# A change to a kernel

A Trainium2 kernel in raw Bass. Each change is traced through the code before it is run; then its result is given, and at the end why.

## The inputs

From the reference program:

~~~python
D_MODEL = 2048
BATCH = 1
SEQ = 256
DEPTH = 1
DEC_BATCH = 8
DEC_SEQ = 1
PAST_LEN = 2048
PAGE_SIZE = 128
N_HEADS = 8
HEAD_DIM = 64
V_DIM = 2 * HEAD_DIM
ATTN_QK_WIDTH = N_HEADS * 2 * HEAD_DIM
ATTN_V_WIDTH = N_HEADS * V_DIM
SSM_WIDTH = D_MODEL // 2
SSM_GROUP = 16
N_GROUPS = SSM_WIDTH // SSM_GROUP
STATE_DIM = 64
D_FF = 5504
CONV_W = 3
NUM_BUCKETS = 32
MAX_EXACT = NUM_BUCKETS // 2
MAX_DISTANCE = 128
Q_BLOCK = 128
LN_EPS = 1e-5
NEG_INF = -1e30
Q_END = ATTN_QK_WIDTH
K_END = 2 * ATTN_QK_WIDTH
V_END = K_END + ATTN_V_WIDTH
U_END = V_END + SSM_WIDTH
GA_END = U_END + D_MODEL
IN_WIDTH = GA_END + D_MODEL
kernel_name = 'diffattn_s5_gated_convffn_deepnorm_step'
~~~

The reference program's inputs, by name, type and shape:

~~~text
x_prompt: float32 [1, 256, 2048]
x_sample: float32 [8, 1, 2048]
cache_k: float32 [1, 160, 128, 8, 2, 64]
cache_v: float32 [1, 160, 128, 8, 128]
state_ssm_re: float32 [1, 8, 64, 64]
state_ssm_im: float32 [1, 8, 64, 64]
state_conv: float32 [1, 8, 2, 11008]
page_table: int32 [8, 16]
rel_bias: float32 [32, 8]
w_in: float32 [1, 2048, 8192]
lambda_q1: float32 [1, 64]
lambda_k1: float32 [1, 64]
lambda_q2: float32 [1, 64]
lambda_k2: float32 [1, 64]
subln_g: float32 [1, 128]
ssm_a_re: float32 [1, 64, 64]
ssm_a_im: float32 [1, 64, 64]
ssm_log_dt: float32 [1, 64]
ssm_b_re: float32 [1, 64, 64, 16]
ssm_b_im: float32 [1, 64, 64, 16]
ssm_c_re: float32 [1, 64, 16, 64]
ssm_c_im: float32 [1, 64, 16, 64]
ssm_d: float32 [1, 1024]
w_glu: float32 [1, 1024, 1024]
w_proj_attn: float32 [1, 1024, 2048]
w_proj_ssm: float32 [1, 1024, 2048]
w_out: float32 [1, 2048, 2048]
ln1_g: float32 [1, 2048]
ln1_b: float32 [1, 2048]
w_up: float32 [1, 2048, 11008]
conv_w: float32 [1, 3, 11008]
conv_b: float32 [1, 11008]
w_down: float32 [1, 5504, 2048]
ln2_g: float32 [1, 2048]
ln2_b: float32 [1, 2048]
~~~

## The kernel

This version passes the check below. Parts that the changes do not touch are left out, as marked.

~~~python
from contextlib import ExitStack
import numpy as np
import concourse.bass as bass
from concourse import mybir
ALU = mybir.AluOpType
ACT = mybir.ActivationFunctionType
AX = mybir.AxisListType
F32 = mybir.dt.float32
I32 = mybir.dt.int32
F32R = mybir.dt.float32r
P = 128
D = 2048
T = 256
B = 8
N = T + B
# ... lines 16 to 22 left out
S = 64
# ... lines 24 to 64 left out
def wait(eng, sem, value):
    if isinstance(value, int) and value <= 0:
        return
    eng.wait_ge(sem, value)
# ... lines 69 to 71 left out
    def did(self, ins):
        ins.then_inc(self.sem, 1)
        self.n += 1
        return self.n
    def wait(self, n=None):
        wait(self.eng, self.sem, self.base + (self.n if n is None else n))
# ... lines 78 to 116 left out
PROJ, OUT = PROJ0 + KT, PROJ0 + 2 * KT
UP = OUT + 2 * FT
LN_BASE = (KT, 2 * KT + 2 * FT)
SPLIT_UP, SPLIT_DOWN = OUT - PROJ0, UP - PROJ0
def build(nc, a, out, scratch):
    with ExitStack() as ctx:
# ... lines 123 to 134 left out
        ones = sb("ones", P)
# ... lines 136 to 151 left out
        NW = N + 2
        gy_hi, gy_lo = overlay(("skip_x_and_hidden", KT * N + 6 * N), ("scaled_sums_hi", KT * NW), ("scaled_sums_lo", KT * NW))
# ... lines 154 to 169 left out
        BIAS = 23936
        bias = [work[:, BIAS + 256 * j:BIAS + 256 * (j + 1)] for j in range(2)]
# ... lines 172 to 177 left out
        o_rows, times, q_rows, xf = cut(256), cut(T), cut(P), cut(2 * PAIRS)
        cut = cutter(work, 21760, 23936)
        score = [cut(288) for _ in range(2)] + [work[:, 12384:12672]]
        s_sb, ax0, sums, w_new = cut(768), cut(512), cut(256), cut(64)
        qk_new, qk_smp = work[:, 19584:19648], work[:, 19648:19712]
        cut = cutter(work, 26048, 26936)
        v_t, v_rows, k_rows = [cut(T), work[:, BIAS + 1536:BIAS + 1792]], cut(T), cut(T)
        cut = cutter(work, 39384, 41496)
        tab = [cut(768) for _ in range(2)]
        p_diff_t = cut(384)
        cut = cutter(work, 41496, 42000)
        bias_pg, new_sc, v_smp = cut(256), cut(P), cut(64)
        cut = cutter(late_par, 0, 1784)
        rot, x_st, scan_par = cut(512), [cut(512) for _ in range(2)], cut(7 * PAIRS)
        cut = cutter(work, 4224, 12672)
        c_rows, b_work, b_pad, x0_rows, toep_rows, x0, lam_prod, whole, ax_tmp = (
            cut(2 * HT * P), cut(2048), cut(2048), cut(512), cut(384), cut(512), cut(P), cut(P), cut(512))
        whole = whole.bitcast(I32)
        s5_rows = yg
        x_rows = work[:, 15488:15488 + 3 * D].rearrange("p (c d) -> p c d", c=3)
        table = k_pages[0:NB + 1, 0:OH_COLS]
        xs_new, u_mask, y_mask = work[:, 19712:20224], work[:, 20224:20480], work[:, 20480:20736]
        xf_rows, xs_rows, kvs_rows = work[:, 20736:20992], work[:, 20992:21504], work[:, 21504:21760]
        gelu_t = work[:, 26936:29048]
        sq_prompt = work[:, 23936:25984]
        state_rows, par_rows, ln_rows = (work[:, 35288:37336], work[:, 37336:37848], work[:, 37848:38360])
        sq_sample, root_sample = times[:, 0:64], times[:, 64:128]
        mask4, signs, bias_nw = small[:, 320:324], small[:, 352:368], small[:, 432:496]
        bank = [ctx.enter_context(nc.psum_tensor(f"bank{i}", [P, 512], F32)) for i in range(8)]
        def chunk_weight(g, k, m):
            first = g % SLOTS * KT * P + (k * len(CHUNKS[g][0]) + m) * P
            return ring[:, first:first + P]
        def slot3(j, k0, k1):
            return ring[:, (j * KT + k0) * P:(j * KT + k1) * P].rearrange("p (k m) -> p k m", m=P)
        def rounded(t, k, width=N):
            return t[:, k * width:(k + 1) * width].bitcast(F32R)
        def weight(t, m, k):
            return rounded(t, (m % 2) * KT + k, P)
        def xtile(k):
            return xt[:, k * N:(k + 1) * N]
        def page(ring4, n):
            return ring4[:, n % 4 * KW:(n % 4 + 1) * KW]
        def key_page(n):
            j = n % K_PLACES
            return k_more if j == 4 else k_pages[:, j * KW:(j + 1) * KW]
        def half_page(n):
            return key_page(n // 2)[:, n % 2 * KW // 2:(n % 2 + 1) * KW // 2]
        def head_of(t, h, width=N):
            return t[:, h * N:h * N + width]
        x3 = xt.rearrange("p (k n) -> p k n", n=N)
        att3 = att.rearrange("p (h n) -> p h n", h=H)
        k_all3 = k_all.rearrange("p (h n) -> p h n", h=H)
        u3 = yg.rearrange("p (t n) -> p t n", t=HT)
        MT = mats.rearrange("p (t c) -> p t c", t=HT)
        fcut = cutter(late, 0, 2144)
        acc = [fcut(N) for _ in range(4)]
        th = [fcut(N) for _ in range(2)]
        up10 = fcut(2 * 10 * UP_PAIRS)
        up_rows = fcut(P)[0:2 * 10 * UP_PAIRS]
        lcut = cutter(work, 23936, 26048)
        one = [lcut(N) for _ in range(7)]
        std_sb, sum_y, sum_sq, mean_y, mean_sq = zip(one[:5], (acc[0], acc[1], acc[2], th[1], acc[3]))
        sq_y = one[5:7], [acc[3], th[0]]
# ... lines 241 to 246 stand in the diff
        y_packed = work[:, 34232:34360]
        std_packed = work[:, 34360:34360 + 4 * B]
        new_stats, stats = norm_stats[:, 0:P], norm_stats[:, N:2 * N]
        Y_CHUNKS = [(0, 0, 2), (0, 1, 3), (0, 2, 4), (1, 0, 1), (0, 3, 0), (1, 1, 7), (2, None, 6), (1, 2, 2), (1, 3, 3)]
        def sems(*names):
            return [sem(n) for n in names]
        wh_ready, wh_used, wl_ready, hn_ready = sems("weights_hi_ready", "weights_hi_used", "weights_lo_ready",
                                                     "h_unsplit_ready")
        ring_in = sems(*(f"weights_in{j}" for j in range(SLOTS)))
        k_in = sems(*(f"k_in{j}" for j in range(K_PLACES)))
        v_in = sems(*(f"v_in{j}" for j in range(4)))
        qb_in = sems("q_broadcast_in0", "q_broadcast_in1")
        xs_in, tab_in, par_in, lam_in, st_in = sems("x_in", "table_in", "params_in", "lambda_in", "state_in")
        rows_in, b_in, c_in, x0_in, page_in = sems("scan_rows_in", "b_in", "c_in", "x0_in", "pages_in")
        toep_out, q_out = sems("toeplitz_out", "q_rows_out")
        toep_in = sems("toeplitz_in0", "toeplitz_in1")
        k_stored, v_stored, out_stored, upr_stored, y_stored = sems(
            "k_stored", "v_stored", "out_stored", "up_rows_stored", "y_stored")
        rel_ready, const_ready, mt_zero, bpad_zero, times_ready = sems(
            "rel_ready", "constants_ready", "matrices_zeroed", "b_padding_zeroed", "times_ready")
        tr, tr_used = sems("setup_transposed", "setup_copied")
        x_piece = sems(*(f"x_piece_in{j}" for j in range(4)))
        x_act, x_dve = sems("x_copied_by_act", "x_copied_by_dve")
        s5_tr, s5_used, s5_act, s5_dve = sems("s5_transposed", "s5_copied", "s5_act_steps", "s5_dve_steps")
        lam_exp, acc_zero = sems("lambda_exp", "pv_sums_zeroed")
        pool_c, dve_c, act_c = sems("pool_chain", "dve_chain", "act_chain")
        slot_done, z_read, zv_read = sems("m_tiles_done", "m_tiles_read_by_act", "m_tiles_read_by_dve")
        mail, mail_read = sems("mail_ready", "mail_read")
        sc_half, sc_done, sc_read, exp_done, pd_ready = sems("scores_half_done", "scores_done", "scores_read", "exp_done", "p_diff_ready")
        tv_ready, tf_ready, tab_ready, b_done, xs_ready, c_done, xf_read, y_ready = sems(
            "turns_ready", "fractions_ready", "rotation_ready", "bu_done", "states_ready", "y_sums_done",
            "final_states_read", "y_ready")
        um_ready, bs_done, xn_ready, cs_done, cs_read, ys_ready = sems(
            "masked_u_ready", "sample_bu_done", "sample_states_ready", "sample_y_done", "sample_y_read", "sample_y_ready")
        qk_ready, smp_ready = sems("new_products_ready", "sample_columns_ready")
        kq_ready, k_free = sems("kq_ready", "k_pages_reduced")
        smax_ready, gmax_ready, ssub_ready, sexp_ready, lsum_ready, v_used = sems(
            "page_max_ready", "global_max_ready", "shifted_ready", "sample_exp_ready", "page_sum_ready", "v_pages_used")
        w_ready, o_copied = sems("map_weights_ready", "sample_pv_copied")
        gelu_act, gelu_dve = sems("gelu_act", "gelu_dve")
        sq_ready, ms_done, root_ready, att_ready, glu_t, ssm_ready, merged_ready, r_ready = sems(
            "squares_ready", "mean_squares", "roots_ready", "att_ready", "glu_tanh", "ssm_ready", "merged_ready",
            "residual_ready")
        late_tr, late_read = sems("late_params_transposed", "late_params_copied")
        first_mean, shifted, sq_done, sq_used, sum_ready, first_centred = sems(
            "first_tile_mean", "shifted_tiles", "shifted_squares", "squares_added", "sum_ready",
            "first_tiles_centred")
# ... lines 294 to 301 stand in the diff
            "statistics_rounded", "statistics_ready", "deviations_transposed")
        packed, stats_zero, new_ready = sems("sample_columns_packed", "sample_statistics_zeroed", "sample_statistics_ready")
        upt_done, upt_read, yt_done, yt_act, yt_dve = sems(
            "up_rows_transposed", "up_rows_copied", "y_transposed", "y_copied_by_act", "y_copied_by_dve")
        block = ctx.enter_context(nc.Block())
        def weights_of(what):
            kind, i = what
            if kind == "glu":
                return w_glu, i * P
            return w_in, {"q": 0, "k": SW, "v": 2 * SW, "u": 3 * SW, "g": 4 * SW}[kind] + i * P
        def load_weights(eng, g):
            group, c = CHUNKS[g]
            w, col = weights_of(group[0])
            width, rows, j = P * len(group), KT * P // len(group), g % SLOTS
            eng.dma_start(ring[:, j * KT * P:(j + 1) * KT * P].rearrange("p (k m) -> p k m", m=width),
                          w[c * rows:(c + 1) * rows, col:col + width].rearrange("(k p) m -> p k m", p=P)
                          ).then_inc(ring_in[j], 16)
        @block.sync
        def _(sp):
            def load_slot(n, j, *parts, split=False):
                if split:
                    sp.wait_ge(wl_ready, n - SLOTS - PROJ0 + 1)
                else:
                    sp.wait_ge(slot_done, FREED_BY[len(CHUNKS) - SLOTS + j] + 1)
                k0 = 0
                for w, rows, col in parts:
                    src = w[0:rows, bass.ds(col, P)].rearrange("(k p) m -> p k m", p=P)
                    sp.dma_start(slot3(j, k0, k0 + rows // P), src).then_inc(ring_in[j], 16)
                    k0 += rows // P
            def load_x(j):
                cols = slice(j * 4 * P, (j + 1) * 4 * P)
                sp.dma_start(x_rows[:, 0:2, cols], a["x_prompt"][0].rearrange("(c p) d -> p c d", p=P)[:, :, cols]
                             ).then_inc(x_piece[j], 16)
            load_x(0)
            sp.dma_start(x_rows[0:B, 2, :], a["x_sample"].rearrange("b o d -> (b o) d")).then_inc(xs_in, 16)
            load_x(1)
            load_weights(sp, 0)
            load_x(2)
            load_x(3)
            load_weights(sp, 1)
            for n, name in enumerate(("ssm_a_re", "ssm_a_im")):
                sp.dma_start(s5_rows[0:PAIRS, n * P:(n + 1) * P],
                             a[name][0].rearrange("(q g) s -> q (g s)", g=2)).then_inc(rows_in, 16)
            sp.dma_start(small[0:PAIRS, 0:2],
                         a["ssm_log_dt"].rearrange("o (q g) -> (o q) g", g=2)).then_inc(rows_in, 16)
            sp.dma_start(table, a["buckets"]).then_inc(tab_in, 16)
            sp.wait_ge(rel_ready, 1)
            sp.dma_start(small[0:NB, 32:32 + H], a["rel_bias"]).then_inc(tab_in, 16)
            sp.dma_start(page_no[0:1, :], a["page_table"].rearrange("(o b) g -> o (b g)", o=1)).then_inc(page_in, 16)
            load_weights(sp, 2)
            load_weights(sp, 3)
            for n, name in enumerate(("ssm_c_re", "ssm_c_im")):
                rows = c_rows[:, n * 1024:(n + 1) * 1024].rearrange("p (t e s) -> p t e s", t=HT, e=2)
                src = a[name][0].rearrange("(t g) c s -> (g c) t s", t=HT)
                for e in range(2):
                    sp.dma_start(rows[:, :, e, :], src).then_inc(c_in, 16)
            for n, name in enumerate(("ssm_b_re", "ssm_b_im")):
                sp.dma_start(b_work[:, n * 512:(n + 1) * 512].rearrange("p (q c) -> p q c", c=C),
                             a[name][0].rearrange("(q g) s c -> (g s) q c", g=2)).then_inc(b_in, 16)
            for r, name in enumerate(("state_ssm_re", "state_ssm_im")):
                for h in range(2):
                    sp.dma_start(x0_rows[:, (2 * r + h) * P:(2 * r + h + 1) * P],
                                 a[name][0, 4 * h:4 * h + 4].rearrange("b (q g) s -> (b q) (g s)", g=2)
# ... lines 365 to 375 left out
            def load_bias(h):
                wait(sp, sc_read, 2 * (h - 1))
                sp.dma_start(bias[h % 2], bass.AP(scratch.tensor, TOEP_AT + 384 * h, [[1, P], [1, 256]])
# ... lines 379 to 486 left out
            def load_up(i, pairs):
                for q in range(pairs):
                    for v in range(2):
                        load_slot(OUT + 12 * i + 2 * q + v, (2 * q + v) % SLOTS,
# ... lines 491 to 533 left out
        def _(pool):
# ... lines 535 to 540 left out
            for tensor, value in ((ones[:, :], 1.0), (mean_w[:, :], 1.0 / D), (v_mean_w[:, :], 1.0 / P),
# ... lines 542 to 585 left out
            def centre(k):
                if k < KT:
                    centred[k] = ch.did(pool.tensor_tensor(xtile(k), xtile(k), mean_y[0], ALU.add))
            def divide(k):
# ... lines 590 to 593 left out
                pool.tensor_tensor(xtile(k), xtile(k), std_sb[0], ALU.mult).then_inc(norm_ready, 1)
# ... lines 595 to 600 left out
            pool.wait_ge(gy_ready, KT + 1)
            centre(4)
            centre(5)
            pool.wait_ge(rstd_ready, 1)
# ... lines 605 to 621 left out
            pool.tensor_copy(std_packed.rearrange("p (g b) -> p g b", g=4), std_sb[1][:, T:N].unsqueeze(1).to_broadcast([P, 4, B])
# ... lines 623 to 628 left out
        def _(pe):
# ... lines 630 to 633 left out
            for _ in range(WARM):
                pe.matmul(bank[7][:, 0:P], ones[:, :], ones[:, :], start=True, stop=True)
# ... lines 636 to 664 left out
            def z_group(group, at={}):
                n, tiles = SLOT[group[0]], y_tiles if group[0][0] == "glu" else x_tiles
                per, step, done = KT // len(group), len(tiles) // 4, 0
                for c in range(len(tiles) // per):
                    g = CHUNK[group[0], c]
                    pe.wait_ge(ring_in[g % SLOTS], 16 * (g // SLOTS + 1))
                    for m in range(len(group)):
                        if c == 0:
                            wait(pe, z_read, n + m - 1)
                        for k in range(c * per, (c + 1) * per):
                            last = pe.matmul(bank[(n + m) % 2][:, 0:N], chunk_weight(g, k - c * per, m), tiles[k],
                                             start=(k == 0), stop=(k == len(tiles) - 1))
                            if k == len(tiles) - 1:
                                last.then_inc(slot_done, 1)
# ... lines 679 to 805 left out
            def global_max(b):
                post(("max", b))
                pe.wait_ge(gmax_ready, b + 1)
                pe.matmul(bank[2][:, 0:16], ones[0:16, :], small[0:16, 528:544], start=True, stop=True).then_inc(mail, 1)
            def denominators(b):
                post(("sums", b))
                pe.wait_ge(lsum_ready, b + 1)
                pe.matmul(bank[2][:, 0:32], ones[:, :], score[b % 3][:, 256:288], start=True, stop=True).then_inc(mail, 1)
# ... lines 814 to 842 left out
            def new_scores():
                post(("new_scores", 0))
                pe.wait_ge(qk_ready, 1)
                for j in range(2):
                    rows = slice(64 * j, 64 * j + 64)
                    last = pe.matmul(bank[2 + 2 * j][:, 0:64], ones[rows, :], qk_new[rows, :], start=True, stop=True)
# ... lines 849 to 973 left out
            def products(m, off, sums, width=N, between=None):
# ... lines 975 to 989 left out
                last.then_inc(slot_done, 1)
# ... lines 991 to 1009 left out
            def statistics(ln):
                pe.wait_ge(sum_ready, ln + 1)
                pe.matmul(bank[7][:, 0:N], mean_w[:, :], sum_y[ln], start=True, stop=False)
# ... lines 1013 to 1017 left out
                pe.matmul(bank[5][:, 0:N], mean_w[:, :], sq_y[ln][1], start=False, stop=True).then_inc(var_done, 1)
# ... lines 1019 to 1030 left out
            gy_parts = [[rounded(t, k, NW) for k in range(KT)] for t in (gy_hi, gy_lo)]
            for t in range(2 * UP_PAIRS):
                pe.wait_ge(zv_read, 2 * KT + max(0, t - 3) - (t == 0))
                products(SPLIT_UP + t, t, [(bank[t % 4], 0, *gy_parts, True, True,
                                            (lambda k: (gy_ready, k + 2)) if t == 0 else None)],
                         NW, (lambda: statistics(0)) if t == 0 else None)
# ... lines 1037 to 1086 left out
            for c in range(2):
                transpose(bank[5][:, c * P:(c + 1) * P], std_sb[1][:, c * P:(c + 1) * P])
# ... lines 1089 to 1098 left out
        def _(act):
            ch = Chain(act, act_c)
            def copy(dst, src, scale=1.0):
                return act.activation(dst, src, ACT.Copy, scale=scale)
            def row(k):
                return s5_rows[0:PAIRS, k * P:(k + 1) * P]
            for k in range(1, KT, 2):
                act.wait_ge(tr, k + 1)
                copy(xtile(k), bank[(2, 3, 6, 7)[k % 4]][:, 0:N]).then_inc(x_act, 1)
# ... lines 1108 to 1113 left out
            act.activation(row(6), row(10), ACT.Sin, scale=TWO_PI_DOWN).then_inc(s5_act, 1)
            act.activation(row(7), row(5), ACT.Sin, scale=-TWO_PI_DOWN, bias=small[0:PAIRS, 4:5]).then_inc(s5_act, 1)
            def evict(what):
# ... lines 1117 to 1119 left out
                act.wait_ge(slot_done, n + 1)
                if kind == "q":
                    copy(head_of(att, i), src).then_inc(z_read, 1)
                elif kind == "k":
                    copy(head_of(k_all, i), src).then_inc(z_read, 1)
                elif kind == "u":
                    copy(head_of(yg, i), src).then_inc(z_read, 1)
                elif kind == "v":
                    wait(act, mail, MAIL["v_rows", i - 2] + 1 if i > 1 else 0)
                    copy(v_smp[:, 8 * i:8 * i + 8], src[:, T:N])
                    copy(v_t[i % 2], src[:, 0:T]).then_inc(z_read, 1)
                elif kind == "g":
                    act.activation(gate[:, i * N:(i + 1) * N], src, ACT.Tanh, scale=0.5).then_inc(z_read, 1)
                else:
                    act.activation(glu[:, i * N:(i + 1) * N], src, ACT.Tanh, scale=0.25).then_inc(z_read, 1)
# ... lines 1135 to 1143 left out
            def setup_copy(n, dst, src):
                act.wait_ge(tr, KT + n + 1)
                copy(dst, src).then_inc(tr_used, 1)
            def turns(n):
# ... lines 1148 to 1150 left out
                act.activation(tab[n % 2][:, 0:256], times, ACT.Identity, scale=scan_par[:, PAIRS + n:PAIRS + n + 1]
                               ).then_inc(tv_ready, 1)
            def rotation(n):
# ... lines 1154 to 1156 left out
                ch.did(act.activation(neg_sin, sin, ACT.Sin, scale=-TWO_PI_DOWN))
                ch.wait()
                act.activation(cos, cos, ACT.Sin, scale=-TWO_PI_DOWN, bias=small[:, 4:5])
                act.activation(sin, sin, ACT.Sin, scale=TWO_PI_DOWN).then_inc(tab_ready, 1)
            def final_states(n):
                act.wait_ge(xs_ready, n + 1)
                copy(xf.rearrange("p (r q) -> p r q", r=2)[:, :, n],
                     x_st[n % 2].rearrange("p (r n) -> p r n", r=2)[:, :, T - 1]).then_inc(xf_read, 1)
            def exps(h, blk):
                act.wait_ge(sc_read, 2 * h + (1 if blk else 2))
                first, width = (0, T) if blk else (512, P)
                for j in range(2):
                    k = 2 * (1 - blk) + j
                    cols = s_sb[:, first + j * width:first + (j + 1) * width]
                    last = act.activation(cols, cols, ACT.Exp, bias=small[:, 420 + k:421 + k],
# ... lines 1172 to 1176 left out
            def key_rows(h):
                take(("k_rows", h))
                wait(act, k_stored, 16 * h)
                copy(k_rows, bank[2][:, 0:T]).then_inc(mail_read, 1)
            def value_rows(h):
                take(("v_rows", h))
                wait(act, v_stored, 16 * h)
                copy(v_rows, bank[2][:, 0:T]).then_inc(mail_read, 1)
            def p_diff_copy(h):
                take(("p_diff", h))
                copy(p_diff_t, bank[2][:, 0:384]).then_inc(mail_read, 1)
            def attention(h):
                take(("attention", h))
                copy(head_of(att, h, T), bank[2][:, 0:T]).then_inc(mail_read, 1)
            def sums_copy(b):
                take(("sums", b))
                copy(sums[:, 32 * b:32 * b + 32], bank[2][:, 0:32]).then_inc(mail_read, 1)
            def combined(b):
                take(("combine", b))
                copy(att3[:, :, T + b].rearrange("p (g e) -> p e g", e=2),
                     bank[2][:, 0:8].rearrange("p (e g) -> p e g", e=2)).then_inc(mail_read, 1)
            def copy_sums(b):
                act.wait_ge(v_used, PAGES * (b + 1))
                wait(act, mail, MAIL["combine", b - 1] + 1 if b else 0)
                copy(o_rows, bank[5][:, 0:2 * P]).then_inc(o_copied, 1)
# ... lines 1202 to 1205 left out
            for first, end in ((0, PAGES - 1), (PAGES - 1, PAGES)):
                far = bank[5][:, (first > 0) * H:(first > 0) * H + H]
                last = copy(bias_pg[:, first * 16:end * 16].rearrange("p (g h j) -> p g h j", h=H, j=2),
# ... lines 1209 to 1219 left out
            copy(qk_smp.rearrange("p (h b) -> p h b", h=H), att3[:, :, T:N]).then_inc(smp_ready, 1)
# ... lines 1221 to 1224 left out
            copy(q_rows[0:64, :], bank[2][0:64, 0:P], HD ** -0.5).then_inc(mail_read, 1)
# ... lines 1226 to 1247 left out
            copy(qk_smp.rearrange("p (h b) -> p h b", h=H), k_all3[:, :, T:N]).then_inc(smp_ready, 1)
# ... lines 1249 to 1251 left out
            for j in range(2):
                last = copy(new_sc.rearrange("p (b h j) -> p j h b", h=H, j=2)[:, j],
# ... lines 1254 to 1308 left out
            act.activation(gelu_t, gelu_t, ACT.Tanh, scale=0.7978845608028654).then_inc(gelu_act, 1)
# ... lines 1310 to 1327 left out
            for c, at in enumerate((3, 4, 6, 7)):
                act.wait_ge(ms_done, c + 1)
                act.activation(sq_prompt[:, c * 512:(c + 1) * 512], bank[at][:, :], ACT.Sqrt,
                               bias=small[:, 5:6]).then_inc(root_ready, 1)
# ... lines 1332 to 1334 left out
            for n, at in enumerate((4, 6, 7)):
                act.wait_ge(late_tr, n + 1)
                copy(conv_state[:, 10 * FT * n:10 * FT * (n + 1)], bank[at][:, 0:10 * FT])
            act.wait_ge(late_tr, 4)
            copy(late_par[:, 2 * FT * 2 * B:2 * FT * (2 * B + 4) + 4 * KT], bank[3][:, 0:8 * FT + 4 * KT])
            copy(conv_state[:, 30 * FT:32 * FT], bank[3][:, 8 * FT + 4 * KT:10 * FT + 4 * KT]).then_inc(late_read, 1)
            take(("kv_sample", 0))
            copy(kvs_rows[0:64, :], bank[2][0:64, 0:T]).then_inc(mail_read, 1)
# ... lines 1343 to 1346 left out
            act.activation(root_sample, bank[5][:, 0:H * B], ACT.Sqrt, bias=small[:, 5:6]).then_inc(root_ready, 1)
            take(("prompt_states", 0))
            copy(xf_rows[0:PAIRS, :], bank[2][0:PAIRS, 0:2 * P]).then_inc(mail_read, 1)
            evict(("g", 30))
            take(("sample_states", 0))
            copy(xs_rows, bank[2][:, :]).then_inc(mail_read, 1)
            def high(g, off, branch=False, k_tiles=KT):
                g, j = g + off // SLOTS, off % SLOTS
                base = 16 * (len(CHUNKS) // SLOTS)
                act.wait_ge(ring_in[j], (g + 1) * 32 + base if branch else (g + 1) * 16 + base + 16 * 4)
                wait(act, wh_used, 4 * g + j - 1)
                wait(act, wl_ready, 4 * g + j - 1)
                act.activation(w_hi[:, (j % 2) * KT * P:(j % 2) * KT * P + k_tiles * P].bitcast(F32R),
                               slot3(j, 0, k_tiles).rearrange("p k m -> p (k m)"), ACT.Copy).then_inc(wh_ready, 1)
            high(0, 0, True)
            evict(("g", 31))
            high(0, 1, True)
            def square(ln, n):
                act.wait_ge(*((zv_read, LN_BASE[ln] + n + 1) if n > 1 else (shifted, 2 * ln + n + 1)))
                wait(act, sq_used, (KT - 2) * ln + max(1, n - 2) if n > 1 else 0)
                act.activation(sq_y[ln][n % 2], xtile(n), ACT.Square).then_inc(sq_done, 1)
            def scaled_sum(n):
                act.wait_ge(gy_ready, 1)
                act.activation(gy_hi[:, n * NW:n * NW + N].bitcast(F32R), xtile(n), ACT.Identity, scale=ln_par[:, n:n + 1],
                               bias=zero).then_inc(gh_ready, 1)
            def deviation(ln):
                act.wait_ge(mean_done, ln + 1)
                act.wait_ge(sq_used, (KT - 2) * (ln + 1))
                act.activation(mean_sq[ln], bank[7][:, 0:N], ACT.Square).then_inc(msq_ready, 1)
                if ln:
                    scaled_y(KT - 1)
                    copy(stats[0:64].bitcast(F32R), bank[7][0:64, 0:N], -1.0).then_inc(stats_hi, 1)
                else:
                    copy(mean_y[ln], bank[7][:, 0:N], -1.0).then_inc(mean_copied, 1)
                act.wait_ge(var_ready, ln + 1)
                act.activation(std_sb[ln], std_sb[ln], ACT.Sqrt, bias=small[:, 6:7]).then_inc(std_ready, 1)
            def scaled(dst, ln, k):
                return act.activation(dst, xtile(k), ACT.Identity, scale=ln_par[:, 32 * ln + k:32 * ln + k + 1],
                                      bias=ln_par[:, 32 * ln + 16 + k:32 * ln + 17 + k])
            for j in range(2, 4):
                high(0, j, True)
            with act.Fori(1, 4) as g:
                for j in range(4):
                    high(g, j, True)
            for n in range(KT + 2):
                high(4 + n // 4, n % 4)
                for t in range(KT):
                    if n == max(1, t) + 2:
                        square(0, t)
                        scaled_sum(t)
            deviation(0)
            h_read = []
            def normalised(k):
                if k < KT:
                    act.wait_ge(norm_ready, k + 1)
                    wait(act, h_ready, k - 3)
                    h_read.append(ch.did(scaled(h_tmp[k % 4], 0, k)))
                if k:
                    ch.wait(h_read[k - 1])
                    scaled(h_hi[:, (k - 1) * N:k * N].bitcast(F32R), 0, k - 1).then_inc(hn_ready, 1)
            def par(w, tile):
                return conv_par[:, bass.ds(w * 2 * FT + tile, 1)]
            def up_rows_copy(i, pairs):
                act.wait_ge(upt_done, i + 1)
                wait(act, upr_stored, 64 * i)
                copy(up_rows[0:20 * pairs], bank[4][0:20 * pairs, 0:P]).then_inc(upt_read, 1)
            first_tails = up10.rearrange("p (v r q) -> p v r q", v=2, q=UP_PAIRS)
            for t in range(2 * UP_PAIRS):
                q, v = t // 2, t % 2
                if v == 0:
                    wait(act, hid_ready, q - 1)
# ... lines 1418 to 1429 stand in the diff
                    normalised(2 * (t - 2) + 1)
                if v:
                    act.wait_ge(tap_done, 2 * q + 1)
                    act.activation(th[q % 2], acc[2 * (q % 2)], ACT.Tanh, scale=0.5).then_inc(th_ready, 1)
            def up(i, pairs):
                tails = up10[:, 0:20 * pairs].rearrange("p (v r q) -> p v r q", v=2, q=pairs)
                for q in range(pairs):
                    wait(act, hid_ready, UP_PAIRS * i + q - 1)
                    for v in range(2):
                        t = 2 * q + v
                        tile = UP_PAIRS * i + q + v * FT
                        high(3 * i + 8, t + 2)
                        act.wait_ge(slot_done, OUT + 12 * i + t + 1)
                        act.activation(acc[t % 4], bank[t % 4][:, 0:N], ACT.Identity, scale=par(2, tile), bias=par(3, tile))
                        if t == 0:
                            wait(act, upt_done, i)
                        copy(tails[:, v, :, q], bank[t % 4][:, T - 2:N]).then_inc(tap0, 1)
                    if q == 0:
                        up_rows_copy(i - 1, UP_PAIRS)
                    act.wait_ge(tap_done, 12 * i + 2 * q + 1)
                    act.activation(th[q % 2], acc[2 * (q % 2)], ACT.Tanh, scale=0.5).then_inc(th_ready, 1)
            with act.Fori(1, FT // UP_PAIRS) as i:
                up(i, UP_PAIRS)
            up(FT // UP_PAIRS, 1)
            up_rows_copy(FT // UP_PAIRS, 1)
            first = SPLIT_DOWN // 4
            def high_down(i, o):
                k0, k1 = DOWN_PARTS[o % 3]
                high(3 * i + first, SPLIT_DOWN % 4 + o, k_tiles=k1 - k0)
            def scaled_y(n):
                act.activation(xtile(n), xtile(n), ACT.Identity, scale=ln_par[:, 32 + n:33 + n], bias=zero
                               ).then_inc(yg_ready, 1)
            def split_rows():
                act.wait_ge(rows_in2, 8 * 16)
                for g in range(4):
                    copy(gb_rows[g], raw_rows[g])
                    act.activation(raw_rows[g], raw_rows[g], ACT.Identity, scale=row_marks[:, 1:2], bias=zero
                                   ).then_inc(rows_hi, 1)
            act.activation(small[:, 588:589], small[:, 6:7], ACT.Sqrt)
            for o in range(2, 3 * KT):
                high_down(0, o)
                for n in range(KT - 1):
                    if o == 3 * max(1, n) + 4:
                        square(1, n)
                        if n == 2:
                            scaled_y(0)
                        if n > 1:
                            scaled_y(n - 1)
                        if n == 11:
                            split_rows()
            act.wait_ge(sum_ready, 2)
            scaled_y(KT - 2)
            square(1, KT - 1)
            deviation(1)
            act.wait_ge(std_ready, 2)
            copy(stats[64:P].bitcast(F32R), std_sb[1][64:P]).then_inc(stats_hi, 1)
            act.wait_ge(rstd_ready, 2)
            for n in range(0, len(Y_CHUNKS), 2):
                c, _, b = Y_CHUNKS[n]
                act.wait_ge(yt_done, n + 1)
                rows = slice(0, P if c < 2 else 4 * B)
                act.activation(big[rows, 512 * n:512 * n + 512], bank[b][rows, :], ACT.Identity, scale=rstd_cols[rows, c:c + 1],
                               bias=zero[rows]).then_inc(yt_act, 1)
        @block.vector
        def _(dve):
# ... lines 1495 to 1497 left out
            def link(ins):
                ch.did(ins)
                ch.wait()
# ... lines 1501 to 1816 left out
            def low(m, off, k_tiles=KT):
                dve.wait_ge(wh_ready, m + 1)
                dve.wait_ge(slot_done, PROJ0 + m - 1)
# ... lines 1820 to 1822 left out
            def merge(i):
                for j in range(4):
# ... lines 1825 to 1828 left out
                    dve.wait_ge(slot_done, PROJ0 + n + 1)
# ... lines 1830 to 1833 left out
                    ch.wait(n1)
                    dve.wait_ge(zv_read, n + 1)
                    link(dve.scalar_tensor_tensor(one, two, 0.25, one, ALU.mult, ALU.add))
                    if j == 0:
                        dve.wait_ge(out_stored, 9 * 16)
                    link(dve.tensor_copy(m_hi[:, bass.ds(n * N, N)].bitcast(F32R), one))
                    dve.tensor_tensor(m_lo[:, bass.ds(n * N, N)].bitcast(F32R), one, m_hi[:, bass.ds(n * N, N)],
                                      ALU.subtract).then_inc(merged_ready, 1)
            low(0, 0)
            merge(0)
            with dve.Fori(1, 4) as i:
                ch.enter(i, 1, 12)
                merge(i)
            ch.leave(3)
            def add_square(ln, n):
                dve.wait_ge(sq_used, (KT - 2) * ln + n - 1)
                dve.wait_ge(sq_done, KT * ln + n + 1)
                dve.tensor_tensor(sum_sq[ln], sum_sq[ln], sq_y[ln][n % 2], ALU.add).then_inc(sq_used, 1)
            def low_sum(n):
                dve.wait_ge(gh_ready, n + 1)
                dve.scalar_tensor_tensor(gy_lo[:, n * NW:n * NW + N].bitcast(F32R), xtile(n), ln_par[:, n:n + 1],
                                         gy_hi[:, n * NW:n * NW + N], ALU.mult, ALU.subtract).then_inc(gy_ready, 1)
            def add_tile(ln, n, count):
                tile, c = xtile(n), bank[6][:, 0:N]
                old = h_hi[:, n * N:(n + 1) * N] if ln else tile
                if n > 1:
                    link(dve.scalar_tensor_tensor(tile, old, 2 * ALPHA, c, ALU.mult, ALU.subtract))
                else:
                    link(dve.tensor_scalar(tile, old, 2 * ALPHA, None, ALU.mult))
                if ln:
                    link(dve.scalar_tensor_tensor(tile, h_lo[:, n * N:(n + 1) * N], 2 * ALPHA, tile, ALU.mult, ALU.add))
                if n == 2:
                    dve.wait_ge(sq_done, KT * ln + 2)
                    dve.tensor_tensor(sum_sq[ln], sq_y[ln][0], sq_y[ln][1], ALU.add).then_inc(sq_used, 1)
                    if not ln:
                        low_sum(0)
                        low_sum(1)
                elif n > 2:
                    add_square(ln, n - 1)
                    if not ln:
                        low_sum(n - 1)
                dve.wait_ge(slot_done, count)
                dve.tensor_tensor(tile, tile, bank[n % 2][:, 0:N], ALU.add).then_inc(zv_read, 1)
                dve.wait_ge(zv_read, LN_BASE[ln] + n + 1)
                if n == 1:
                    dve.wait_ge(first_mean, ln + 1)
                    for k in range(2):
                        dve.tensor_tensor(xtile(k), xtile(k), c, ALU.subtract).then_inc(shifted, 1)
                    dve.wait_ge(shifted, 2 * ln + 2)
                    link(dve.tensor_tensor(sum_y[ln], xtile(0), xtile(1), ALU.add))
                elif 1 < n < KT - 2:
                    link(dve.tensor_tensor(sum_y[ln], sum_y[ln], tile, ALU.add))
                elif n == KT - 2:
                    dve.tensor_tensor(sum_y[ln], sum_y[ln], tile, ALU.add).then_inc(sum_ready, 1)
            def deviation(ln):
                dve.wait_ge(var_done, ln + 1)
                dve.wait_ge(msq_ready, ln + 1)
                dve.tensor_tensor(std_sb[ln], bank[5][:, 0:N], mean_sq[ln], ALU.subtract).then_inc(var_ready, 1)
                if not ln:
                    dve.wait_ge(mean_copied, 1)
                    first = x3[:, 0:4, :]
                    dve.tensor_tensor(first, first, mean_y[0].unsqueeze(1).to_broadcast([P, 4, N]), ALU.add
                                      ).then_inc(first_centred, 1)
# ... lines 1897 to 1902 stand in the diff
            link(dve.tensor_reduce(row_marks, ident[:, :].rearrange("p (a b) -> p b a", b=32)[:, 0:2, :], AX.X, ALU.add))
            ch.did(dve.tensor_tensor(row_sign, row_marks[:, 0:1], row_marks[:, 1:2], ALU.subtract))
            link(dve.tensor_copy(gy_cols[0].bitcast(F32R), ln1))
            dve.tensor_tensor(gy_cols[1].bitcast(F32R), ln1, gy_cols[0], ALU.subtract).then_inc(gy_ready, 1)
            for n in range(KT):
                low(KT + n + 1, n + 1)
                add_tile(0, n, PROJ + n + 1)
            low_sum(KT - 1)
            low(SPLIT_UP + 1, 1)
            deviation(0)
            state3 = conv_state.rearrange("p (b i t) -> p t b i", b=B, i=2)
            def taps(i, t, tile):
                y, ps = acc[t % 4], bank[t % 4]
                def par(w):
                    return conv_par[:, bass.ds(w * 2 * FT + tile, 1)]
                def old(i):
                    return state3[:, bass.ds(tile, 1), :, i].rearrange("p o b -> p (o b)")
                dve.wait_ge(tap0, 12 * i + t + 1)
                n1 = ch.did(dve.scalar_tensor_tensor(y[:, 1:T], ps[:, 0:T - 1], par(1), y[:, 1:T], ALU.mult, ALU.add))
                n2 = ch.did(dve.scalar_tensor_tensor(y[:, T:N], old(1), par(1), y[:, T:N], ALU.mult, ALU.add))
                ch.wait(n1)
                dve.scalar_tensor_tensor(y[:, 2:T], ps[:, 0:T - 2], par(0), y[:, 2:T], ALU.mult, ALU.add
                                         ).then_inc(zv_read, 1)
                ch.wait(n2)
                dve.scalar_tensor_tensor(y[:, T:N], old(0), par(0), y[:, T:N], ALU.mult, ALU.add
                                         ).then_inc(tap_done, 1)
            def hidden_pair(i, q):
                dve.wait_ge(th_ready, UP_PAIRS * i + q + 1)
                link(dve.scalar_tensor_tensor(th[q % 2], th[q % 2], 1.0, acc[2 * (q % 2)], ALU.add, ALU.mult))
                dve.wait_ge(tap_done, 12 * i + 2 * q + 2)
                hidden = bass.ds((UP_PAIRS * i + q) * N, N)
                link(dve.tensor_tensor(th[q % 2], th[q % 2], acc[2 * (q % 2) + 1], ALU.mult))
                link(dve.tensor_copy(hid_hi[:, hidden].bitcast(F32R), th[q % 2]))
                dve.tensor_tensor(hid_lo[:, hidden].bitcast(F32R), th[q % 2], hid_hi[:, hidden], ALU.subtract
                                  ).then_inc(hid_ready, 1)
            low(SPLIT_UP + 2, 2)
            dve.wait_ge(mean_copied, 1)
# ... lines 1940 to 1947 stand in the diff
                if t % 2:
                    hidden_pair(0, t // 2)
            def up(i, pairs):
                for q in range(pairs):
                    for v in range(2):
                        low(SPLIT_UP + 12 * i + 2 * q + v + 1, 2 * q + v + 1)
                        taps(i, 2 * q + v, UP_PAIRS * i + q + v * FT)
                    hidden_pair(i, q)
            with dve.Fori(1, FT // UP_PAIRS) as i:
                ch.enter(i, 1, 7 * UP_PAIRS)
                up(i, UP_PAIRS)
            ch.leave(FT // UP_PAIRS - 1)
            up(FT // UP_PAIRS, 1)
            for n in range(KT):
                for o in range(3 * n + 1, min(3 * n + 4, 3 * KT)):
                    k0, k1 = DOWN_PARTS[o % 3]
                    low(SPLIT_DOWN + o, SPLIT_DOWN + o, k1 - k0)
                add_tile(1, n, UP + 3 * n + 3)
                if n == 12:
                    for g in range(4):
                        dve.wait_ge(rows_hi, g + 1)
                        dve.scalar_tensor_tensor(gb_rows[g], norm_rows[:, 512 * g:512 * g + 512], row_sign, raw_rows[g], ALU.mult, ALU.add
                                                 ).then_inc(rows_ready, 1)
            deviation(1)
            dve.wait_ge(stats_hi, 1)
            dve.scalar_tensor_tensor(stats[32:64].bitcast(F32R), bank[7][32:64, 0:N], -1.0, stats[32:64], ALU.mult, ALU.subtract
                                     ).then_inc(stats_ready, 1)
            dve.wait_ge(stats_hi, 2)
            dve.tensor_tensor(stats[96:P].bitcast(F32R), std_sb[1][96:P], stats[96:P], ALU.subtract).then_inc(stats_ready, 1)
            dve.wait_ge(rstd_tr, 1)
            ch.did(dve.reciprocal(rstd_cols[:, 0:2], bank[5][:, 0:2 * P].rearrange("p (c r) -> p c r", c=2)[:, :, 0]))
            dve.reciprocal(rstd_cols[0:4 * B, 2:3], bank[5][0:4 * B, 2 * P:2 * P + 1]).then_inc(rstd_ready, 1)
            ch.wait()
            dve.wait_ge(rstd_ready, 2)
            for n in range(1, len(Y_CHUNKS), 2):
                c, _, b = Y_CHUNKS[n]
                dve.wait_ge(yt_done, n + 1)
                dve.tensor_scalar(big[:, 512 * n:512 * n + 512], bank[b][:, :], rstd_cols[:, c:c + 1], None, ALU.mult
                                  ).then_inc(yt_dve, 1)
_OUTS = [
    ("y_prompt", (T, D), (1, T, D)),
    ("y_sample", (B, D), (B, 1, D)),
    ("k_prompt", (T, KW), (1, 1, T, H, 2, HD)),
    ("v_prompt", (T, SW), (1, 1, T, H, P)),
    ("ssm_re_prompt", (PAIRS, P), (1, 1, G, S)),
    ("ssm_im_prompt", (PAIRS, P), (1, 1, G, S)),
    ("conv_prompt", (2, 2 * FF), (1, 1, 2, 2 * FF)),
    ("k_sample", (B, KW), (1, B, 1, H, 2, HD)),
    ("v_sample", (B, SW), (1, B, 1, H, P)),
    ("ssm_re_sample", (B * PAIRS, P), (1, B, G, S)),
    ("ssm_im_sample", (B * PAIRS, P), (1, B, G, S)),
    ("conv_sample", (1, B, 2, 2 * FF), (1, B, 2, 2 * FF)),
]
def kernel(**inputs):
    import concourse.bacc as _bacc
    from concourse.bass_utils import run_bass_kernel_spmd as _run
    nc = _bacc.Bacc("TRN2", target_bir_lowering=False, num_devices=1)
    arrays, args, outs = {}, {}, {}
    named = {name: np.ascontiguousarray(array) for name, array in inputs.items()}
    named["buckets"] = bucket_table()
    for name, array in named.items():
        arrays[f"in_{name}"] = array
        args[name] = nc.dram_tensor(f"in_{name}", array.shape, mybir.dt.from_np(array.dtype), kind="ExternalInput").ap()
# ... lines 2011 to 2016 left out
~~~

## The check

Each version is built for the chip and then run in the instruction-level simulator with its race detector on. The run must end, and the outputs must be finite and agree with the reference within bounds. A version can fail by a data race, a semaphore race, a deadlock, NaN or inf, wrong values, a read of memory that it has not written, or a refusal by the build. The simulator fills memory that was never written with NaN and refuses most reads of bytes that still belong to an earlier tile.

## Change 1, to the kernel above

~~~diff
--- before.py
+++ after.py
@@ -241,6 +241,7 @@
         h_tmp = [work[:, 14320 + N * j:14320 + N * (j + 1)] for j in range(4)]
         w_cols = [small[:, 64 + 2 * j:66 + 2 * j] for j in range(2)]
         zero = small[:, 68:69]
+        offset = sq_y[0]
         row_marks, row_sign, rstd_cols = small[:, 70:72], small[:, 72:73], small[:, 76:79]
         raw_rows = [late_par[:, 512 * g:512 * g + 512] for g in range(3)] + [work[:, 41216:41728]]
         gb_rows = [norm_rows[:, 512 * g:512 * g + 512].bitcast(F32R) for g in range(4)]
@@ -294,8 +295,9 @@
         mean_done, msq_ready, mean_copied, var_done, var_ready, std_ready, norm_ready, h_ready = sems(
             "mean_done", "square_of_mean_ready", "mean_copied", "mean_square_done", "var_ready", "std_ready",
             "normalised", "h_ready")
-        gh_ready, gy_ready, rstd_ready, wc_ready, uc_ready = sems(
-            "scaled_hi_ready", "scaled_sums_ready", "reciprocal_ready", "weight_columns_ready", "up_scaled")
+        gh_ready, gy_ready, rstd_ready, wc_ready, uc_ready, sr_ready, offset_ready = sems(
+            "scaled_hi_ready", "scaled_sums_ready", "reciprocal_ready", "weight_columns_ready", "up_scaled", "scaled_mean_ready",
+            "up_offset_ready")
         tap0, tap_done, th_ready, th_used, hid_ready = sems("tap0", "taps_done", "tanh_ready", "tanh_used", "hidden_ready")
         rows_zero, rows_in2, rows_hi, rows_ready, yg_ready, stats_hi, stats_ready, rstd_tr = sems(
             "norm_rows_zeroed", "norm_rows_in", "norm_rows_rounded", "norm_rows_ready", "scaled_y_ready",
@@ -1418,12 +1420,14 @@
                 high(8, t + 2)
                 act.wait_ge(slot_done, OUT + t + 1)
                 copy(w_cols[v], bank[t % 4][:, N:NW]).then_inc(wc_ready, 1)
+                if t == 0:
+                    act.wait_ge(sr_ready, 1)
+                act.wait_ge(wc_ready, t + 1)
+                act.activation(offset[v], sum_y[0], ACT.Identity, scale=w_cols[v][:, 0:1], bias=w_cols[v][:, 1:2]
+                               ).then_inc(offset_ready, 1)
                 if 2 <= t <= 10:
                     normalised(2 * (t - 2))
                 act.wait_ge(uc_ready, t + 1)
-                ch.did(act.activation(bank[t % 4][:, 0:N], bank[t % 4][:, 0:N], ACT.Identity, scale=ones[:, 0:1],
-                                      bias=w_cols[v][:, 1:2]))
-                ch.wait()
                 act.activation(acc[t % 4], bank[t % 4][:, 0:N], ACT.Identity, scale=par(2, q + v * FT), bias=par(3, q + v * FT))
                 copy(first_tails[:, v, :, q], bank[t % 4][:, T - 2:N]).then_inc(tap0, 1)
                 if 2 <= t <= 9:
@@ -1897,6 +1901,7 @@
                     dve.wait_ge(std_ready, 1)
                     dve.reciprocal(std_sb[ln], std_sb[ln]).then_inc(rstd_ready, 1)
                     dve.wait_ge(rstd_ready, 1)
+                    dve.tensor_tensor(sum_y[0], mean_y[0], std_sb[0], ALU.mult).then_inc(sr_ready, 1)
             gy_cols = [t[:, :].rearrange("p (k n) -> p n k", n=NW)[:, N:NW, :] for t in (gy_hi, gy_lo)]
             ln1 = ln_par[:, 0:2 * KT].rearrange("p (w k) -> p w k", w=2)
             ch.did(dve.memset(zero, 0.0))
@@ -1940,8 +1945,9 @@
             for t in range(2 * UP_PAIRS):
                 raw = bank[t % 4][:, 0:N]
                 dve.wait_ge(wc_ready, t + 1)
-                link(dve.scalar_tensor_tensor(raw, mean_y[0], w_cols[t % 2][:, 0:1], raw, ALU.mult, ALU.add))
-                dve.tensor_tensor(raw, raw, std_sb[0], ALU.mult).then_inc(uc_ready, 1)
+                link(dve.tensor_tensor(raw, raw, std_sb[0], ALU.mult))
+                dve.wait_ge(offset_ready, t + 1)
+                dve.tensor_tensor(raw, raw, offset[t % 2], ALU.add).then_inc(uc_ready, 1)
                 if 0 < t < 2 * UP_PAIRS - 1:
                     low(SPLIT_UP + t + 2, t + 2)
                 taps(0, t, t // 2 + t % 2 * FT)
~~~

### Trace

1. Hunks in order.
- Hunk 1: new name `offset = sq_y[0]`, which is `one[5:7]`, two [P, N] slices of `work`.
- Hunk 2: new semaphores `sr_ready`, `offset_ready`.
- Hunk 3 (ScalarE, first up loop): adds waits on `sr_ready` and `wc_ready` and an Identity activation `offset[v] = w0 * sum_y[0] + w1` that increments `offset_ready`. Removes the in-place bias activation on `bank[t % 4][:, 0:N]` and its `ch.did`/`ch.wait()`.
- Hunk 4 (VectorE, `deviation(0)`): writes `sum_y[0] = mean_y[0] * std_sb[0]`, increments `sr_ready`.
- Hunk 5 (VectorE, first up loop): `raw *= std_sb[0]`, wait on `offset_ready`, `raw += offset[t % 2]`, increments `uc_ready`.

2. Addresses. N = 264, KT = 16, and 2·UP_PAIRS = 12 from the `12 * i` counts. `one` is cut from 23936 in steps of 264: `std_sb[0]` = one[0], `sum_y[0]` = one[2−1] = one[1], `sum_sq[0]` = one[2], `mean_y[0]` = one[3], `mean_sq[0]` = one[4], and `offset` = one[5], one[6], ending at 25784. The ln = 1 copies live in `acc` and `th`, so `std_sb[1]`, `sum_y[1]` and `sq_y[1]` do not overlap `offset`. `h_tmp` starts at 14320, well apart.

3. Arithmetic. Old: (raw + (−mean)·w0)·rstd + w1. New: raw·rstd + ((−mean·rstd)·w0 + w1). `mean_y[0]` is `copy(mean_y[ln], bank[7][:, 0:N], -1.0)`, and `std_sb[0]` holds the reciprocal after `rstd_ready`. The forms are equal algebraically. The mean is taken after the shift by `c`, so no large cancellation arises in fp32.

4. Is `sum_y[0]` free when VectorE overwrites it? Its TensorE reader is `pe.matmul(bank[7][:, 0:N], mean_w[:, :], sum_y[ln], start=True, stop=False)`, first in `statistics`. The last matmul there increments `var_done`, and VectorE's `deviation` begins with `dve.wait_ge(var_done, ln + 1)`. The Trainium skill, "TensorE: Matmul & The Clock Gate", states that matmuls complete in program order, so that read has ended. The earlier VectorE writer incremented `sum_ready`, which TensorE waited on. No printed GpSimd line reads `sum_y[0]`; `centre` and `divide` read `mean_y[0]` and `std_sb[0]` only.

5. Inputs of the new VectorE product. `mean_y[0]` is covered by `dve.wait_ge(mean_copied, 1)`. `std_sb[0]` is written by the reciprocal just above, and `dve.wait_ge(rstd_ready, 1)` stands between them, which is the same-engine wait that is required. All operands are SBUF from partition 0. The line sits under `if not ln`, so `sr_ready` reaches exactly 1.

6. Is `offset` free at its first writes? The last readers of `sq_y[0]` on VectorE are the n == 2 sum and `add_square(0, 2..14)`, giving 1 + 13 = 14 = KT − 2 increments of `sq_used`. ScalarE's `deviation(0)` waits `sq_used >= 14` before the loop. On TensorE, `sq_y[ln][1]` is read by the matmul that increments `var_done`. The chain is `var_done` → VectorE → `sr_ready` → `act.wait_ge(sr_ready, 1)` at t = 0, ahead of both first writes. Any read of `sq_y[0][0]` in the left-out lines 1013 to 1017 precedes that matmul in program order.

7. ScalarE's own earlier writes. `square(0, 14)` wrote one[5], and `add_square(0, 14)` waited `sq_done >= 15` before the 14th `sq_used`. `square(0, 15)` wrote one[6]; the wait on `sq_done` for TensorE's read lies in the left-out lines 1013 to 1017, ahead of `var_done`. That read feeds the chain of step 6.

8. ScalarE reads `w_cols[v]` that it has just written. `copy(w_cols[v], bank[t % 4][:, N:NW]).then_inc(wc_ready, 1)` is followed by `act.wait_ge(wc_ready, t + 1)`. One increment per trip makes the values 1, 2, …, 12, met only by that trip's copy. Scale and bias are both [P, 1] fp32 SBUF pointers, the same form as `scaled`.

9. Reuse of `offset[v]` every second trip. At t = 2 ScalarE overwrites `offset[0]`, last read by VectorE's add of t = 0, which incremented `uc_ready` to 1. ScalarE waited `uc_ready >= 1` in trip 0 and `>= 2` in trip 1. At t = 7 the reader is t = 5 (`uc_ready` 6), waited in trip 5. At t = 11 the reader is t = 9, value 10, waited in trip 9. The previous write (trip t − 2) incremented `offset_ready`, which VectorE waited on before that same `uc_ready`. Both hazards close on `act.wait_ge(uc_ready, t + 1)`.

10. Reuse of `w_cols[v]`. The copy at t = 2 overwrites what the offset activation of t = 0 read. The chain is `offset_ready` 1 → VectorE add → `uc_ready` 1 → ScalarE's wait in trip 0. The write is therefore ordered by semaphores, not by queue order alone.

11. The removed `ch.wait()`. It ordered the in-place bank write before the `acc` activation. With no ScalarE write to the bank left, the `acc` activation and the `first_tails` copy read only VectorE's result, behind `uc_ready >= t + 1`. The removed wait also drained earlier `ch.did` work, namely `scaled(h_tmp[k % 4], 0, k)`. Inside `normalised`, `ch.wait(h_read[k - 1])` uses the stored count, so it adapts to the 12 missing increments. Reuse of `h_tmp` is guarded by `wait(act, h_ready, k - 3)`. After the loop, the printed ScalarE code uses no `ch.enter`, so no constant depends on the chain count.

12. PSUM bank sharing. ScalarE reads `bank[t % 4][:, N:NW]`, and VectorE touches the bank only after `wc_ready >= t + 1`. Between that point and `uc_ready`, ScalarE's offset activation and `normalised` touch SBUF only. `taps` waits `tap0 >= t + 1`, raised by the later of ScalarE's two reads. Each VectorE instruction has one PSUM input, as the Trainium skill, "PSUM — Partial Sum Buffer", requires, and writes fp32. `link` orders the multiply before the add.

13. VectorE chain count. One `link` is removed and one added per trip, so `ch.enter(i, 1, 7 * UP_PAIRS)` sees the same base.

14. Deadlock? At t = 0 ScalarE waits on `sr_ready`, which needs `std_ready` (raised in ScalarE's `deviation(0)`, earlier), `var_done` and `mean_copied`. In VectorE's stream, `low(SPLIT_UP + 1, 1)` precedes `deviation(0)` and needs `wh_ready >= SPLIT_UP + 2`. ScalarE issued 16 + 18 = 34 `high` calls before `deviation(0)`, and SPLIT_UP = 2·KT = 32, so 34 is met. VectorE's wait on `offset_ready >= t + 1` is met before `normalised` and before ScalarE's wait on `uc_ready`. ScalarE reaches trip t's offset just after the `wc_ready` increment that VectorE already needed. No cycle forms.

15. Weighing. No race, count mismatch or illegal operand appears in the printed lines. The riskiest new access is the first write of `offset[1]` over `sq_y[0][1]`, read by TensorE. It is closed by `act.wait_ge(sr_ready, 1)` downstream of `dve.wait_ge(var_done, ln + 1)`. The forecast is a pass.

Verdict before the run: it passes the check (chance of passing: 88 in 100).

### Result

The version passed the check. It also gave the right result on a Trainium2 chip.

## Why change 1 passed

A near version failed with a data race:

~~~text
PsumBankConflict: PSUM bank conflict (core 0): DVE READ(bank0) and the earlier Activation READ(bank0) both use PSUM bank 0, partitions 0-31, and nothing orders them: the earlier instruction is Activation instruction #542 and engine DVE is only synchronized with Activation instructions through #541.
Prior Instruction I-13851 : ACT Activation wait:S[m_tiles_done]>=105 out=[dt.float32@small_set+64:[[592, 128], [1, 2]]] in=[dt.float32@bank0_set+264:[[512, 128], [1, 2]], 0, 1, 0] func=ActivationFunctionType.Copy  update:S[act_chain]++1
[cut]
~~~

From that version to this one:

~~~diff
--- before.py
+++ after.py
@@ -296,6 +296,7 @@
             "mean_done", "square_of_mean_ready", "mean_copied", "mean_square_done", "var_ready", "std_ready",
             "normalised", "h_ready")
-        gh_ready, gy_ready, rstd_ready, wc_ready, uc_ready, sr_ready = sems(
-            "scaled_hi_ready", "scaled_sums_ready", "reciprocal_ready", "weight_columns_ready", "up_scaled", "scaled_mean_ready")
+        gh_ready, gy_ready, rstd_ready, wc_ready, uc_ready, sr_ready, offset_ready = sems(
+            "scaled_hi_ready", "scaled_sums_ready", "reciprocal_ready", "weight_columns_ready", "up_scaled", "scaled_mean_ready",
+            "up_offset_ready")
         tap0, tap_done, th_ready, th_used, hid_ready = sems("tap0", "taps_done", "tanh_ready", "tanh_used", "hidden_ready")
         rows_zero, rows_in2, rows_hi, rows_ready, yg_ready, stats_hi, stats_ready, rstd_tr = sems(
@@ -1419,9 +1420,10 @@
                 high(8, t + 2)
                 act.wait_ge(slot_done, OUT + t + 1)
-                ch.did(copy(w_cols[v], bank[t % 4][:, N:NW]))
+                copy(w_cols[v], bank[t % 4][:, N:NW]).then_inc(wc_ready, 1)
                 if t == 0:
                     act.wait_ge(sr_ready, 1)
-                ch.wait()
-                act.activation(offset[v], sum_y[0], ACT.Identity, scale=w_cols[v][:, 0:1], bias=w_cols[v][:, 1:2]).then_inc(wc_ready, 1)
+                act.wait_ge(wc_ready, t + 1)
+                act.activation(offset[v], sum_y[0], ACT.Identity, scale=w_cols[v][:, 0:1], bias=w_cols[v][:, 1:2]
+                               ).then_inc(offset_ready, 1)
                 if 2 <= t <= 10:
                     normalised(2 * (t - 2))
@@ -1943,7 +1945,7 @@
             for t in range(2 * UP_PAIRS):
                 raw = bank[t % 4][:, 0:N]
-                dve.wait_ge(slot_done, OUT + t + 1)
+                dve.wait_ge(wc_ready, t + 1)
                 link(dve.tensor_tensor(raw, raw, std_sb[0], ALU.mult))
-                dve.wait_ge(wc_ready, t + 1)
+                dve.wait_ge(offset_ready, t + 1)
                 dve.tensor_tensor(raw, raw, offset[t % 2], ALU.add).then_inc(uc_ready, 1)
                 if 0 < t < 2 * UP_PAIRS - 1:
~~~

The weakest place is `bank[t % 4]` in the first up loop, where ScalarE reads columns `N:NW` while VectorE reads and rewrites `0:N`. The Trainium skill, "PSUM — Partial Sum Buffer", states the deciding rule: two engines on one bank and quadrant at once collide, even read against read and on disjoint columns. The message agrees.

The order comes from `copy(w_cols[v], bank[t % 4][:, N:NW]).then_inc(wc_ready, 1)` and from `dve.wait_ge(wc_ready, t + 1)` ahead of `link(dve.tensor_tensor(raw, raw, std_sb[0], ALU.mult))`. Both lines are kept from the kernel before the change.

In the near version the copy incremented only ScalarE's chain (`update:S[act_chain]++1`), and the multiply waited on `dve.wait_ge(slot_done, OUT + t + 1)`. That is the increment that also releases the copy (`S[m_tiles_done]>=105`). I-13851 reads `bank0_set+264`, two columns from N = 264, into `small_set+64`, which is `w_cols[0]`. The VectorE instruction is cut from the message; it is likely the multiply at t = 0. The `wc_ready` wait stood only before the add, one instruction too late.

The passing version gives the add its own wait on `offset_ready`. Its offset activation touches SBUF only, so it may overlap the multiply. The near version on a chip: not run.

The trace in hindsight. The forecast was right. Step 12 decided it: "VectorE touches the bank only after `wc_ready >= t + 1`" names the wait that the near version lacked before its multiply. Step 15 ranked the first write of `offset[1]` as the riskiest access, while the near version's run points to the bank sharing of step 12.

Steps 4, 6 and 7 rested partly on left-out lines: GpSimd readers of `sum_y[0]`, and TensorE's wait on `sq_done` inside `statistics`. KT = 16 and 2·UP_PAIRS = 12 were inferred, not printed. The pass shows that the race detector found no unordered access at those places.

To carry over. When work on a PSUM tile is reshuffled between ScalarE and VectorE, check that each access is ordered after the other engine's preceding access to that bank and quadrant, directly or through a chain of waits; a wait that both engines make on the matmul that filled it does not order the two. Reads and disjoint columns count too.
